# A change to a kernel

A Trainium2 kernel in raw Bass. Each change is traced through the code before it is run; then its result is given, and at the end why.

## The inputs

From the reference program:

~~~python
D_MODEL = 1024
BATCH = 1
SEQ = 512
DEPTH = 1
DEC_BATCH = 8
DEC_SEQ = 1
PAST_LEN = 4096
PAGE_SIZE = 128
D_CONV = D_MODEL // 2
D_RWKV = D_MODEL - D_CONV
D_MIX = D_CONV + D_RWKV
CONV_W = 31
HEAD_DIM = 64
N_HEADS = D_RWKV // HEAD_DIM
LORA_W = 64
LORA_A = 64
LORA_G = 160
D_SHIFT = 3 * D_RWKV + LORA_W + LORA_A + LORA_G
D_IN = 2 * D_CONV + D_SHIFT
V_COL = 2 * D_CONV + 2 * D_RWKV
GN_EPS = 64e-5
LN_EPS = 1e-5
N_EXPERTS = 64
D_EXPERT = 256
TOP_K = 8
N_GROUPS = 8
TOPK_GROUPS = 4
ROUTED_SCALE = 2.5
MOE_BLOCK = 128
ALPHA = (2.0 * DEPTH) ** 0.25
BETA = (8.0 * DEPTH) ** -0.25
kernel_name = "hymba_conformer_rwkv7_moe_deepnorm_step"
~~~

The reference program's inputs, by name, type and shape:

~~~text
x_prompt: float32 [1, 512, 1024]
x_sample: float32 [8, 1, 1024]
state_conv: float32 [1, 8, 30, 512]
state_shift: float32 [1, 8, 1824]
state_wkv: float32 [1, 8, 8, 64, 64]
w_in: float32 [1, 1024, 2848]
mu_shift: float32 [1, 1824]
conv_w: float32 [1, 31, 512]
conv_b: float32 [1, 512]
conv_ln_g: float32 [1, 512]
conv_ln_b: float32 [1, 512]
w0: float32 [1, 512]
w_up: float32 [1, 64, 512]
a0: float32 [1, 512]
a_up: float32 [1, 64, 512]
g_up: float32 [1, 160, 512]
k_k: float32 [1, 512]
k_a: float32 [1, 512]
r_k: float32 [1, 8, 64]
gn_g: float32 [1, 512]
gn_b: float32 [1, 512]
w_out: float32 [1, 1024, 1024]
ln1_g: float32 [1, 1024]
ln1_b: float32 [1, 1024]
router_w: float32 [1, 1024, 64]
router_bias: float32 [1, 64]
exp_gate: float32 [1, 64, 1024, 256]
exp_up: float32 [1, 64, 1024, 256]
exp_down: float32 [1, 64, 256, 1024]
sh_gate: float32 [1, 1024, 256]
sh_up: float32 [1, 1024, 256]
sh_down: float32 [1, 256, 1024]
ln2_g: float32 [1, 1024]
ln2_b: float32 [1, 1024]
~~~

## The kernel

This version passes the check below. Parts that the changes do not touch are left out, as marked.

~~~python
from contextlib import ExitStack
import concourse.bass as bass
from concourse import mybir
F32 = mybir.dt.float32
U32 = mybir.dt.uint32
BF16 = mybir.dt.bfloat16
ALU = mybir.AluOpType
ACT = mybir.ActivationFunctionType
AX = mybir.AxisListType.X
P = 128
D = 1024
KD = D // P
T = 512
B = 8
TT = T + B
HALF = TT // 2
TM = T // P
DC = 512
# ... lines 19 to 24 left out
LG = 160
# ... lines 26 to 29 left out
E = 64
FE = 256
# ... lines 32 to 37 left out
SLOTS = 6
STEPS = 2 * NB
FIRST = 2
EXPERT_FLOATS = 3 * KD * FE
# ... lines 42 to 46 left out
TOK_TILES = [(i * P, P) for i in range(TM)] + [(T, B)]
NT = len(TOK_TILES)
GLU = [[("glu_a", i), ("glu_gate", i)] for i in range(CT)]
COLS = GLU[0] + GLU[1] + [("lora", 0)] + [(kind, i) for i in range(CT) for kind in "kr"] + GLU[2] \
    + [("v", i) for i in range(CT)] + GLU[3] + [("gate0", 0), ("gate1", 0)]
NCOL = len(COLS)
LATE = 2
# ... lines 54 to 68 left out
        self.eng, self.sem, self.state = eng, sem, state
# ... lines 70 to 73 left out
def cols(i):
    t0, n = TOK_TILES[i]
# ... lines 76 to 84 left out
def view(t, at, *shape):
    size = 1
    for n in shape:
        size *= n
    names = "abcde"[:len(shape)]
    return t[:, at:at + size].rearrange(f"p ({' '.join(names)}) -> p {' '.join(names)}", **dict(zip(names, shape)))
# ... lines 91 to 114 left out
def prepare(nc, m, ctx_out):
    SETS = TM * H
    with ExitStack() as ctx:
        def ps(name, shape, dt=F32):
            return ctx.enter_context(nc.psum_tensor(name, shape, dt))
        def sem(name):
            m.spent.append(ctx_out.enter_context(nc.semaphore(name)))
            return m.spent[-1]
# ... lines 123 to 149 left out
        pz = ps("pz", [P, 2, 1024])
# ... lines 151 to 180 left out
        scaled = sem("scaled")
# ... lines 182 to 210 left out
        with nc.Block() as block:
# ... lines 212 to 247 left out
            def _(act):
# ... lines 249 to 266 left out
                def drain(c):
                    kind, i = COLS[c]
# ... lines 269 to 273 left out
                    elif kind == "glu_gate":
                        if i >= 1:
                            act.wait_ge(glu_used, i)
                        nc.scalar.activation(halves(m.glu_sig[:]), z, ACT.Sigmoid).then_inc(m.tile_taken, 1)
                    else:
# ... lines 279 to 283 left out
                        nc.scalar.activation(halves(m.zs(kind, i)[0:w, :]), z, ACT.Copy, scale=keep[0:w, s:s + 1]).then_inc(m.tile_taken, 1)
# ... lines 285 to 334 left out
                nc.scalar.activation(m.zs("lora", 0)[0:LW, :], m.zs("lora", 0)[0:LW, :], ACT.Tanh).then_inc(tanh_ready, 1)
# ... lines 336 to 376 left out
            def _(pe):
# ... lines 378 to 412 left out
                def col(c, halfway=None):
# ... lines 414 to 428 left out
                def decays(i):
# ... lines 430 to 434 left out
                    over_pa(lora_w[0:LW, i * P:(i + 1) * P], m.zs("lora", 0)[0:LW, :]).then_inc(decay_done, 1)
                def rates(i):
                    pe.wait_ge(decay_taken, i + 1)
                    over_pa(lora_w[LW:P, i * P:(i + 1) * P], m.zs("lora", 0)[LW:P, :]).then_inc(rate_done, 1)
# ... lines 439 to 450 left out
                def turn_rows(u):
# ... lines 452 to 454 left out
                    if what == "a":
                        pe.wait_ge(scaled, i + 1)
# ... lines 457 to 547 left out
            def _(dve):
# ... lines 549 to 581 left out
                def shift(kind, i=0):
# ... lines 583 to 585 left out
                    dve.wait_ge(m.tile_taken, at_col[kind, i] + 1)
# ... lines 587 to 594 left out
                def scale_keys(i):
# ... lines 596 to 614 left out
                    nc.vector.tensor_tensor(chunks(k_end[:]), chunks(k_grown[:, i, :]), to_end, ALU.mult).then_inc(scaled, 1)
# ... lines 616 to 677 left out
            def _(pool):
                constants(nc, m, consts_ready, all_consts)(pool)
                copy = nc.gpsimd.tensor_copy
                for i in range(CT):
# ... lines 682 to 684 left out
                    copy(m.sample_vec[:, 3, i, :], m.zs("k", i)[:, T:TT]).then_inc(sample_kept, 1)
                    pool.wait_ge(shifted, 2 * at_shift["r", i] + 2)
                    copy(m.sample_vec[:, 4, i, :], m.zs("r", i)[:, T:TT]).then_inc(sample_kept, 1)
# ... lines 688 to 691 left out
                for i in range(CT):
                    pool.wait_ge(shifted, 2 * at_shift["v", i] + 2)
                    copy(m.sample_vec[:, 5, i, :], m.zs("v", i)[:, T:TT]).then_inc(sample_kept, 1)
# ... lines 695 to 700 left out
        self.before = (q + 1) // 2
# ... lines 702 to 706 left out
def lists(nc, m, ctx_out):
    def sb(name, shape, dt=F32):
        return ctx_out.enter_context(nc.sbuf_tensor(name, shape, dt))
    def sem(name):
        return ctx_out.enter_context(nc.semaphore(name))
# ... lines 712 to 715 left out
    m.row = sb("row", [CAP, STEPS], U32)
# ... lines 717 to 741 left out
        last = nc.tensor.matmul(pl[0:CAP, s % 2, 0:6], m.member[:, s % 2, i, :],
                                m.table[:, bass.ds(q, 1), i, :].rearrange("p o c -> p (o c)"),
                                start=(i == 0), stop=(i == NT - 1))
# ... lines 745 to 747 left out
    entry, spare, token, row, weight = m.entry, m.spare, m.token, m.row, m.weight
# ... lines 749 to 779 left out
def recur_and_mix(nc, m, ctx_out):
# ... lines 781 to 783 left out
    ORDER = [0, 1, 2, TM, 3]
# ... lines 785 to 798 left out
    with ExitStack() as ctx:
        def ps(name, shape, dt=F32):
            return ctx.enter_context(nc.psum_tensor(name, shape, dt))
        def sem(name):
            return ctx_out.enter_context(nc.semaphore(name))
# ... lines 804 to 814 left out
        sample_o = tail_rows[0:B, 1, :]
        y_sq = view(m.arena, m.AT_X1, DC)
        gate = view(m.arena, m.AT_X1 + DC, DC)
        late_rows = view(m.arena, m.AT_X1, LATE, 1 + TT)
        outer = view(m.arena, m.AT_X1 + ZB * (1 + TT) + TT, SLICE, N)
# ... lines 820 to 826 stand in the diff
        s_keys = view(m.arena, m.AT_BUSY + 3 * DC + 12 * H + 64, 2, N)
        s_dots = view(m.arena, m.AT_BUSY + 3 * DC + 12 * H + 64 + 2 * N, 2)
        outer_late = view(m.arena, m.AT_X1 + TM * D, SLICE, N)
        sv, sval = m.sv, m.sval
# ... lines 831 to 835 left out
        pz = ps("pz_late", [P, 512])
        pm = ph[:, 0, :].rearrange("p (c n) -> p c n", c=2)
        pw = ph[:, 1, :].rearrange("p (c n) -> p c n", c=2)
        py = pt
        pst = pst_bank[:, 0:CT * N].rearrange("p (i n) -> p i n", i=CT)
        plog = pst_bank[:, 0:NT * E].rearrange("p (i e) -> p i e", i=NT)
        ppos = pz[:, 0:(NT + 1) * E].rearrange("p (i e) -> p i e", i=NT + 1)
# ... lines 843 to 846 left out
        w_out = m.w_out_half
# ... lines 848 to 853 left out
        def while_inverse_is_over(*shape):
            at, size = free[0], 1
# ... lines 856 to 859 left out
            return view(m.arena, at, *shape)
# ... lines 861 to 864 left out
        aggr = while_inverse_is_over(4)
        before = while_inverse_is_over(P)
# ... lines 867 to 890 left out
        g_up_loaded = sem("g_up_loaded")
# ... lines 892 to 912 left out
        row_done = sem("row_done")
        row_taken = sem("row_taken")
# ... lines 915 to 918 left out
        inverted = sem("gn_inverted")
# ... lines 920 to 933 left out
        gates_ready = sem("gates_ready")
# ... lines 935 to 964 left out
        m.px = (pst_bank, pz)
# ... lines 966 to 969 left out
        late = COLS[NCOL - LATE:]
        COLUMN = {1: 2, 3: 3}
        SHIFT = {2: 0, 5: 1}
        ROWS = [("col", 0), ("col", 1)]
        for n in range(NCH):
            ROWS += [("col", COLUMN[n])] if n in COLUMN else []
            ROWS += [("tail", n // 2)] if n % 2 == 0 and n < 10 else []
            ROWS += [("gate", ORDER[NORMALISE[n]])] if n in NORMALISE else []
            ROWS += [("out", ORDER[TURN[n]])] if n in TURN else []
        ROWS += [("out", 1), ("gate", 2), ("final", 0), ("out", 2), ("gate", TM), ("out", TM), ("gate", 3), ("out", 3)]
        use = {r: n for n, r in enumerate(ROWS)}
        def rows(h):
            return slice(N * (h % 2), N * (h % 2) + N)
        def tile(pos):
            t0, n = TOK_TILES[ORDER[pos]]
            return ORDER[pos], t0, n
        def slot(pos):
            return ORDER[pos] % 2 if ORDER[pos] < TM else 2
        def y_of(pos):
            return y[:, slot(pos), :] if ORDER[pos] < TM else sample_y
        def o_of(pos):
            return o[:, slot(pos), :] if ORDER[pos] < TM else sample_o
# ... lines 992 to 998 left out
        with nc.Block() as block:
            @block.sync
            def _(sp):
                for s in range(4, 6):
                    store_sample(sp, m, s)
                for b in range(2):
                    sp.wait_ge(m.sample_stored[b], 16 * 3)
                for half in range(2):
                    sp.dma_start(m.sv[half::2, :, :], m.scr_sample[0:5].rearrange("s b (h n) -> (b h) s n", n=N)).then_inc(m.sample_loaded, 16)
# ... lines 1008 to 1014 stand in the diff
                    sp.wait_ge(row_taken, use["tail", t] + 1)
                    if t == 0:
                        sp.dma_start(m.new_conv_p, tail_rows[0:30, 0, :]).then_inc(tails_stored[0], 16)
                        sp.dma_start(m.new_conv_s[:, CW - 2, :], tail_rows[30:38, 0, :]).then_inc(tails_stored[0], 16)
                    else:
# ... lines 1020 to 1032 stand in the diff
                sp.wait_ge(move_done, 2 * TM)
                sp.wait_ge(step_done, NCH)
                for i in range(2):
                    sp.dma_start(x_rows[:, i, :], m.x_prompt[i * P:(i + 1) * P, :]).then_inc(x_loaded[i], 16)
                sp.wait_ge(y_done, TM)
# ... lines 1038 to 1045 left out
                sp.wait_ge(row_taken, use["final", 0] + 1)
# ... lines 1047 to 1050 left out
                def load_x(i):
                    t0, n = TOK_TILES[i]
                    sp.wait_ge(x_used, i - 1)
                    src = m.x_prompt[t0:t0 + n, :] if i < TM else m.x_sample
                    sp.dma_start(x_rows[0:n, i % 2, :], src).then_inc(x_loaded[i % 2], 16)
                def store_x1(i):
                    t0, n = TOK_TILES[i]
                    sp.wait_ge(x1_ready, i + 1)
                    sp.dma_start(m.scr_x1[t0:t0 + n, :], x1[0:n, i, :]).then_inc(x1_stored, 16)
                sp.wait_ge(row_taken, use["gate", 3] + 1)
# ... lines 1061 to 1064 left out
                sp.wait_ge(row_done, use["out", 3] + 1)
# ... lines 1066 to 1099 left out
            def _(pool):
# ... lines 1101 to 1119 left out
                for b in range(2):
                    pool.wait_ge(sh_up_ready, 2 + b)
                    half = slice(HALF * b, HALF * (b + 1))
# ... lines 1123 to 1129 left out
            def _(pe):
                def row_free(what, i):
                    k = use[what, i]
                    if k >= 1:
                        pe.wait_ge(row_taken, k)
                def push(j):
                    if j >= 1:
                        pe.wait_ge(w2_taken, j)
                    for h in range(H):
                        for c in range(CM):
                            q, hc = slice(L * c, L * (c + 1)), slice(h * N, (h + 1) * N)
# ... lines 1141 to 1144 left out
                    for h in range(H):
                        for c in range(CM):
                            q, hc = slice(L * c, L * (c + 1)), slice(h * N, (h + 1) * N)
                            last = nc.tensor.matmul(pw[q, 1, hc], m.inverse[q, H * j + h, :], m.a_rows[q, j, hc], start=True, stop=True)
                    last.then_inc(w1_done, 1)
                def solve_push(j):
                    pe.wait_ge(push_taken, j + 1)
                    for h in range(H):
                        for c in range(CM):
                            q, hc = slice(L * c, L * (c + 1)), slice(h * N, (h + 1) * N)
                            last = nc.tensor.matmul(pw[q, 0, hc], m.inverse[q, H * j + h, :], pushed[q, hc], start=True, stop=True)
                    last.then_inc(w2_done, 1)
                def reads(j):
# ... lines 1158 to 1160 left out
                    if j >= 2:
                        pe.wait_ge(centred, ORDER.index(j - 2) + 1)
                    for d in range(2):
# ... lines 1164 to 1166 left out
                        for h in range(H):
                            for b in range(2):
                                c = 2 * b + d
                                q, hc = slice(L * c, L * (c + 1)), slice(h * N, (h + 1) * N)
# ... lines 1171 to 1173 left out
                def moves_of(g):
# ... lines 1175 to 1180 left out
                    for i in range(CT):
                        for h in (2 * i, 2 * i + 1):
                            hc = slice(h * N, (h + 1) * N)
                            for c in range(2):
                                q = slice(L * (2 * (g % 2) + c), L * (2 * (g % 2) + c + 1))
                                nc.tensor.matmul(p_move[rows(h), c, 0, i, :], w1[q, hc], m.b_rows[q, j, hc], start=True, stop=True)
                        for h in (2 * i, 2 * i + 1):
                            hc = slice(h * N, (h + 1) * N)
                            for c in range(2):
                                q = slice(L * (2 * (g % 2) + c), L * (2 * (g % 2) + c + 1))
                                nc.tensor.matmul(p_move[rows(h), c, 1, i, :], m.k_rows[q, j, hc], m.v_rows[q, j, hc], start=True, stop=False)
                        for h in (2 * i, 2 * i + 1):
                            hc = slice(h * N, (h + 1) * N)
                            for c in range(2):
                                q = slice(L * (2 * (g % 2) + c), L * (2 * (g % 2) + c + 1))
# ... lines 1196 to 1206 left out
                def outputs(j):
                    pe.wait_ge(state_ready, CM * j + CM)
                    pe.wait_ge(read_taken, min(j + 2, TM))
                    if j >= 1:
                        pe.wait_ge(centred, ORDER.index(j - 1) + 1)
                    for i in range(CT):
# ... lines 1213 to 1217 left out
                        for h in (2 * i, 2 * i + 1):
                            hc = slice(h * N, (h + 1) * N)
                            for c in range(CM):
                                q = slice(L * c, L * (c + 1))
                                nc.tensor.matmul(p_out[q, h % 2, i, :], m.inside[q, j, h, 1, :], m.v_rows[q, j, hc], start=False, stop=False)
                            for c in range(CM):
                                q = slice(L * c, L * (c + 1))
                                last = nc.tensor.matmul(p_out[q, h % 2, i, :], m.inside[q, j, h, 2, :], w2[q, j % 2, hc], start=False, stop=True)
                    last.then_inc(y_done, 1)
                def turn_tails(t):
                    row_free("tail", t)
                    if t == 0:
                        for i in range(CT):
                            last = nc.tensor.transpose(pz[0:38, i * P:(i + 1) * P], m.u_pad[:, i, T:T + 38], m.ident[:])
                    else:
                        for k, s in enumerate(tail_columns(t)):
                            w = column(*SHIFTED[s])[1]
                            last = nc.tensor.transpose(pz[0:1 + B, k * P:k * P + w], m.z_last[0:w, s, :], m.ident[0:w, 0:w])
                    last.then_inc(row_done, 1)
                def gates(i):
# ... lines 1238 to 1247 stand in the diff
                    row_free("out", i)
                    pe.wait_ge(o_ready, pos + 1)
                    for k in range(CT):
                        last = nc.tensor.transpose(pz[:, k * P:k * P + n], o_of(pos)[0:n, k * P:(k + 1) * P], m.ident[0:n, 0:n])
                    last.then_inc(row_done, 1)
# ... lines 1253 to 1258 left out
                def turn(i):
                    t0, n = TOK_TILES[i]
# ... lines 1261 to 1269 left out
                def logits(i):
                    t0, n = TOK_TILES[i]
                    pe.wait_ge(x1_t_ready, 2 * (i + 1))
                    for k in range(KD):
                        last = nc.tensor.matmul(plog[0:n, i, :], x1_t[:, k, t0:t0 + n], router_w[:, k, :], start=(k == 0), stop=(k == KD - 1))
# ... lines 1275 to 1281 left out
                def mix_part(i, part, halfway=None):
                    t0, n = TOK_TILES[i]
                    if part == 0:
                        pe.wait_ge(row_taken, use["out", i] + 1)
                    else:
                        pe.wait_ge(conv_ready, CT)
                    for c in range(2):
                        if i == 0 and part == 0:
                            pe.wait_ge(m.w_out_loaded[c], 16)
                        if c == 1 and halfway is not None:
                            halfway()
                        for k in range(CT):
                            lhs, kw = (m.o_t[:, k, t0:t0 + n], CT + k) if part == 0 else (m.conv[:, k, t0:t0 + n], k)
                            last = nc.tensor.matmul(ph[0:n, i % 2, c * 512:(c + 1) * 512], lhs, w_out[c][:, kw, :],
# ... lines 1296 to 1298 left out
                def mix_sample():
                    t0, n = TOK_TILES[TM]
                    pe.wait_ge(row_taken, use["out", TM] + 1)
                    for k in range(KD):
                        lhs, kw = (m.o_t[:, k, t0:t0 + n], CT + k) if k < CT else (m.conv[:, k - CT, t0:t0 + n], k - CT)
                        for c in range(4):
                            last = nc.tensor.matmul(quarter(ph[:, TM % 2, :], c), lhs, w_out[c // 2][:, kw, QD * (c % 2):QD * (c % 2 + 1)],
                                                    start=(k == 0), stop=(k == KD - 1))
                    last.then_inc(mixed, 1)
                def late_column(u):
                    c, b = NCOL - LATE + u // 2, u % 2
                    w = column(*COLS[c])[1]
                    row_free("col", u)
                    pe.wait_ge(m.w_loaded[c % WB], 16 * (c // WB + 1))
                    for k in range(KD):
                        last = nc.tensor.matmul(pz[0:w, 0:HALF], m.w_col[:, c % WB, k, 0:w], halves(m.x_t[:, k, :])[:, b, :],
                                                start=(k == 0), stop=(k == KD - 1))
                    last.then_inc(row_done, 1)
# ... lines 1317 to 1323 left out
                for n in range(NCH):
# ... lines 1325 to 1337 left out
                    if n in NORMALISE:
                        gates(ORDER[NORMALISE[n]])
# ... lines 1340 to 1344 left out
                    if n in TURN:
                        turn_out(ORDER[TURN[n]])
# ... lines 1347 to 1362 left out
                for h in range(H):
                    half = pz[0:N, h // 2 * N:(h // 2 + 1) * N] if h % 2 == 0 else pst[0:N, h // 2, :]
                    last = nc.tensor.transpose(half, state[rows(h), NCH % RING, h // 2, :], m.ident[rows(h), rows(h)])
                last.then_inc(row_done, 1)
# ... lines 1367 to 1370 left out
                pe.wait_ge(centred, ORDER.index(TM - 1) + 1)
# ... lines 1372 to 1408 left out
                for i, (t0, n) in enumerate(TOK_TILES):
# ... lines 1410 to 1412 left out
                    if i < TM:
                        for c in range(2):
                            for j in range(2):
                                last = nc.tensor.matmul(ph[0:n, 1 - i % 2, c * 512:(c + 1) * 512], sh_h[:, j, t0:t0 + n], sh_d[:, j, c * 512:(c + 1) * 512],
                                                        start=(j == 0), stop=(j == 1))
                    else:
                        for j in range(2):
                            for c in range(4):
                                last = nc.tensor.matmul(quarter(ph[:, 1 - i % 2, :], c), sh_h[:, j, t0:t0 + n], sh_d[:, j, QD * c:QD * (c + 1)],
# ... lines 1422 to 1429 left out
            def _(act):
                def row(what, i):
                    act.wait_ge(row_done, use[what, i] + 1)
# ... lines 1433 to 1452 left out
                def copy_tails(t):
# ... lines 1454 to 1456 left out
                    if t == 0:
                        nc.scalar.copy(tail_rows[:, 0, :], pz[0:38, :]).then_inc(row_taken, 1)
                    else:
                        w = tail_width(t)
                        nc.scalar.copy(tail_rows[0:1 + B, t % 2, 0:w], pz[0:1 + B, 0:w]).then_inc(row_taken, 1)
                def copy_gate(i):
                    pos, n = ORDER.index(i), TOK_TILES[i][1]
# ... lines 1464 to 1466 left out
                    nc.scalar.copy(gate[0:n, :], pz[0:n, :]).then_inc(row_taken, 1)
                def copy_out(i):
                    t0, n = TOK_TILES[i]
                    row("out", i)
                    nc.scalar.copy(m.o_t[:, :, t0:t0 + n],
                                   pz[:].rearrange("p (k t) -> p k t", k=CT)[:, :, 0:n]).then_inc(row_taken, 1)
                def square(pos):
                    i, t0, n = tile(pos)
# ... lines 1475 to 1478 left out
                def scale_bonus(pos):
                    i, t0, n = tile(pos)
                    if 2 <= i < TM:
                        act.wait_ge(row_done, use["out", i - 2] + 1)
                    if i == TM:
                        act.wait_ge(tails_stored[1], 16 * 4)
                    for h in range(H):
                        hc = slice(h * N, (h + 1) * N)
# ... lines 1487 to 1492 left out
                def normalise(pos):
                    n = tile(pos)[2]
                    act.wait_ge(inverted, pos + 1)
                    for h in range(H):
                        hc = slice(h * N, (h + 1) * N)
# ... lines 1498 to 1500 left out
                def take_column(u):
                    kind, i = late[u // 2]
                    w, s, b = column(kind, i)[1], SHIFTED.index(late[u // 2]), u % 2
                    row("col", u)
                    if b == 1:
                        nc.scalar.copy(m.z_last[0:w, s, :], pz[0:w, HALF - B - 1:HALF])
                    nc.scalar.copy(late_rows[0:w, u // 2, 1 + HALF * b:1 + HALF * (b + 1)], pz[0:w, 0:HALF])
                    nc.scalar.activation(halves(m.zs(kind, i)[0:w, :])[:, b, :], pz[0:w, 0:HALF], ACT.Copy,
                                         scale=m.keep[0:w, s:s + 1]).then_inc(row_taken, 1)
# ... lines 1510 to 1515 left out
                for n in range(NCH):
# ... lines 1517 to 1524 left out
                        copy_push(j + 1)
                    if n % 2 == 0 and n < 10:
                        copy_tails(n // 2)
                    if n == 7:
# ... lines 1529 to 1535 stand in the diff
                        normalise(NORMALISE[n])
                        copy_gate(ORDER[NORMALISE[n]])
                    if c == 2 and j + 1 < TM:
                        copy_moves(2 * j + 2)
                    if c == 3 and j + 1 < TM:
                        copy_moves(2 * j + 3)
                    if n in TURN:
                        copy_out(ORDER[TURN[n]])
# ... lines 1544 to 1558 left out
                for i in range(CT):
# ... lines 1560 to 1562 left out
                    nc.scalar.activation(sq[:, i, :], m.conv[:, i, :], ACT.Sigmoid, **affine)
                    nc.scalar.activation(m.conv[:, i, :], m.conv[:, i, :], ACT.Identity, **affine).then_inc(conv_gated, 1)
                row("final", 0)
                nc.scalar.copy(state_rows[:, 0::2, :], pz[0:N, 0:CT * N].rearrange("v (i k) -> v i k", i=CT))
                nc.scalar.copy(state_rows[:, 1::2, :], pst[0:N]).then_inc(row_taken, 1)
# ... lines 1568 to 1579 left out
                for i, (t0, n) in enumerate(TOK_TILES):
                    act.wait_ge(var_ready, i + 1)
                    nc.scalar.activation(aggr[0:n, 2:3], aggr[0:n, 1:2], ACT.Sqrt, bias=m.eps_ln[0:n, :]).then_inc(ln_rooted, 1)
# ... lines 1583 to 1589 left out
                    for half in range(2):
                        act.wait_ge(x1_turned, 2 * i + half + 1)
                        nc.scalar.copy(x1_t[:, 4 * half:4 * half + 4, t0:t0 + n],
# ... lines 1593 to 1595 left out
                nc.scalar.activation(scores[:, 0:TM, :], plog[:, 0:TM, :], ACT.Sigmoid)
                nc.scalar.activation(scores[0:B, TM, :], plog[0:B, TM, :], ACT.Sigmoid).then_inc(scores_ready, 1)
                act.wait_ge(sample_state_ready, 2)
                for j in range(2):
# ... lines 1600 to 1602 left out
                    nc.scalar.activation(halves(sh_sig[:]), banks(ph[:, 1, :]), ACT.Sigmoid)
# ... lines 1604 to 1611 left out
                def store_f(i):
                    t0, n = TOK_TILES[i]
                    act.wait_ge(f_taken, 2 * (i + 1))
                    act.dma_start(m.scr_f[t0:t0 + n, :], x1[0:n, i, :]).then_inc(m.f_stored[i], 16)
# ... lines 1616 to 1627 left out
            def _(dve):
# ... lines 1629 to 1632 left out
                def centre(pos):
                    i, t0, n = tile(pos)
# ... lines 1635 to 1644 left out
                    tt(yv, src, mean.unsqueeze(3).broadcast_to([n, 2, CT, N]), ALU.subtract).then_inc(centred, 1)
# ... lines 1646 to 1649 left out
                def invert(pos):
                    n = tile(pos)[2]
                    dve.wait_ge(rooted, pos + 1)
                    nc.vector.reciprocal(stat[0:n, slot(pos), 2, :], stat[0:n, slot(pos), 3, :]).then_inc(inverted, 1)
                def finish_out(pos):
                    i, t0, n = tile(pos)
# ... lines 1656 to 1663 left out
                    dve.wait_ge(row_taken, use["gate", i] + 1)
                    tt(oi, oi, gate[0:n, :], ALU.mult).then_inc(o_ready, 1)
                def shift_late(u):
                    kind, i = late[u]
                    w, s = column(kind, i)[1], SHIFTED.index(late[u])
                    z = m.zs(kind, i)
                    dve.wait_ge(row_taken, use["col", 2 * u + 1] + 1)
# ... lines 1671 to 1678 left out
                def sample_reads(part):
                    vs = slice(part * SLICE, (part + 1) * SLICE)
# ... lines 1681 to 1685 left out
                def sample_kept_part(part):
                    vs = slice(part * SLICE, (part + 1) * SLICE)
# ... lines 1688 to 1696 left out
                def sample_state(part):
                    vs = slice(part * SLICE, (part + 1) * SLICE)
# ... lines 1699 to 1710 left out
                for n in range(NCH):
# ... lines 1712 to 1731 left out
                    elif n < 4:
                        sample_kept_part(n - 2)
                    elif n == 4:
# ... lines 1735 to 1750 left out
                def layer_norm(i, n):
# ... lines 1752 to 1757 left out
                    for c in range(2):
                        cs = slice(c * 512, (c + 1) * 512)
# ... lines 1760 to 1767 left out
                    nc.vector.bn_aggr(aggr[0:n, 0:2], stats[0:n, :, :]).then_inc(var_ready, 1)
                    dve.wait_ge(var_ready, i + 1)
                    dve.wait_ge(ln_rooted, i + 1)
                    ch.link(nc.vector.reciprocal(aggr[0:n, 3:4], aggr[0:n, 2:3]))
                    ch.link(nc.vector.tensor_scalar(x1[0:n, i, :], x1[0:n, i, :], aggr[0:n, 0:1], aggr[0:n, 3:4], ALU.subtract, ALU.mult))
# ... lines 1773 to 1798 left out
                for i, (_, n) in enumerate(TOK_TILES):
# ... lines 1800 to 1821 left out
                ch.link(nc.vector.tensor_scalar(grp[:], keep[:], 1.0, BIG, ALU.subtract, ALU.mult))
# ... lines 1823 to 1841 left out
                for part in range(3):
                    col = m.table[:, :, :, 3 + part]
                    ch.link(nc.vector.tensor_copy(col, by_tile(scores[:])))
                    if part < 2:
                        ch.link(nc.vector.tensor_tensor(scores[:], scores[:], col.rearrange("p e i -> p i e"), ALU.subtract))
# ... lines 1847 to 1851 left out
                ch.link(nc.vector.tensor_scalar(m.position[:], by_tile(sel[:]), 1.0, None, ALU.subtract))
# ... lines 1853 to 1860 left out
                def residual(i):
# ... lines 1862 to 1868 left out
                    for c in range(2):
                        cs = slice(c * 512, (c + 1) * 512)
# ... lines 1871 to 1882 left out
def experts(nc, m, ctx_out, work):
    x_list, weight, row = m.x_list, m.weight, m.row
    gathered, added, x_turned, weight_ready, waits_over = m.gathered, m.added, m.x_turned, m.weight_ready, m.waits_over
    def sb(name, shape, dt=F32):
        return ctx_out.enter_context(nc.sbuf_tensor(name, shape, dt))
    def sem(name):
        return ctx_out.enter_context(nc.semaphore(name))
# ... lines 1890 to 1909 left out
    KA = 512 // CAP if 512 // CAP < KD else KD // 2
# ... lines 1911 to 1938 left out
    f_scaled = [f_at(i)[:, 1, :] for i in range(NT)]
    f_unused = [place(m, EXPERT_FLOATS * (1 + i) + KD * FE, 2, D) for i in range(TM)]
    ORDER = (NT - 1,) + tuple(range(TM))
    ln2_g, ln2_b = (m.expert_down[(E - SLOTS) % SLOTS][:, i, :] for i in range(2))
    ln2_loaded = sem("ln2_loaded")
    stats = view(m.arena, 0, 2, 6)
    root_first = view(m.arena, 16, 1)
    aggr = view(m.arena, 32, NT, 4)
    f_loaded = [sem(f"f_loaded{i}") for i in range(NT)]
    stats_ready = sem("stats_ready")
    mean_ready = sem("ln2_mean_ready")
    square_ready = sem("ln2_square_ready")
    rooted = sem("ln2_rooted")
    inverted = sem("ln2_inverted")
    scaled = sem("ln2_scaled")
    out_ready = sem("out_ready")
    out_stored = sem("out_stored")
    def each_job(eng, body, expert=True):
        eng.wait_ge(jobs_counted, 2)
        n = eng.value_load(m.job_table[0:1, 0:1], min_val=0, max_val=m.EXTRA)
        with eng.If(n > 0):
# ... lines 1960 to 1963 left out
    def root(act, i, scale):
        n = TOK_TILES[i][1]
        nc.scalar.activation(aggr[0:n, i, 2:3], aggr[0:n, i, 1:2], ACT.Sqrt, scale=scale, bias=m.eps_ln[0:n, :]).then_inc(rooted, 1)
    def mean(act, i):
        nc.scalar.activation(f_unused[i][:, 0, :], f[i], ACT.Copy, scale=1.0 / D, accum_out=aggr[:, i, 0:1]).then_inc(mean_ready, 1)
    def squares(act, i):
        nc.scalar.activation(f_unused[i][:, 1, :], f[i], ACT.Square, scale=-1.0, bias=aggr[:, i, 0:1],
                             accum_out=aggr[:, i, 1:2]).then_inc(square_ready, 1)
    def scale_row(dve, i):
        n = TOK_TILES[i][1]
        nc.vector.scalar_tensor_tensor(f_scaled[i][0:n, :], f[i][0:n, :], aggr[0:n, i, 0:1], ln2_g[0:n, :],
                                       ALU.subtract, ALU.mult).then_inc(scaled, 1)
    def invert_root(dve, at, i):
        n = TOK_TILES[i][1]
        dve.wait_ge(rooted, at + 1)
        nc.vector.reciprocal(aggr[0:n, i, 3:4], aggr[0:n, i, 2:3]).then_inc(inverted, 1)
    def shift_row(dve, at, i):
        n = TOK_TILES[i][1]
        dve.wait_ge(inverted, at + 1)
        dve.wait_ge(scaled, at + 1)
        nc.vector.scalar_tensor_tensor(f_scaled[i][0:n, :], f_scaled[i][0:n, :], aggr[0:n, i, 3:4], ln2_b[0:n, :],
                                       ALU.mult, ALU.add).then_inc(out_ready, 1)
    def turn_list(pe, job):
        q, s = job.q, job.s
        pe.wait_ge(gathered[s], 16 * job.turn + 16)
        if job.has_before(1):
            pe.wait_ge(x_ready, 2 * q)
        v = x_list[:, s, :].rearrange("t (p k) -> t k p", k=KD)
        for k in range(KD):
            bank, at = (0, k) if k < KA else (1, k - KA)
            last = nc.tensor.transpose(px[bank][:, at * CAP:(at + 1) * CAP], v[:, k, :], m.ident[0:CAP, 0:CAP])
            if k in (KA - 1, KD - 1):
                last.then_inc(x_turned, 1)
    def copy_turned(act, job):
        q, s = job.q, job.s
        for bank, (k0, k1) in enumerate(((0, KA), (KA, KD))):
# ... lines 2000 to 2021 left out
    def gate_act(act, job):
        q, s = job.q, job.s
        act.wait_ge(gu_done, q + 1)
        nc.scalar.activation(sig[:, s % 2].rearrange("p j t -> p (j t)"), pgu[:, s % 2, 0:2 * CAP], ACT.Sigmoid).then_inc(sig_ready, 1)
# ... lines 2026 to 2067 left out
    def sync(sp):
# ... lines 2069 to 2078 left out
        sp.dma_start(ln2_g, m.vec["ln2_g"].broadcast_to([P, D])).then_inc(ln2_loaded, 16)
        sp.dma_start(ln2_b, m.vec["ln2_b"].broadcast_to([P, D])).then_inc(ln2_loaded, 16)
# ... lines 2081 to 2086 left out
            sp.dma_start(o_down.rearrange("p j d -> p (j d)"), pick(m.exp_down)).then_inc(o_weights_loaded, 16)
        each_job(sp, body)
        sp.wait_ge(overflow_over, 1)
        for b in range(2):
            sp.wait_ge(added[b], 16 * (E // 2))
        for i in ORDER:
            t0, n = TOK_TILES[i]
            sp.dma_start(f[i][0:n, :], m.scr_f[t0:t0 + n, :]).then_inc(f_loaded[i], 16)
        for at, i in enumerate(ORDER):
            t0, n = TOK_TILES[i]
            sp.wait_ge(out_ready, at + 1)
            dst = m.y_prompt[t0:t0 + n, :] if i < TM else m.y_sample
            sp.dma_start(dst, f_scaled[i][0:n, :]).then_inc(out_stored, 16)
        sp.wait_ge(out_stored, 16 * NT)
    def tensor(pe):
        turn_list(pe, Job(1))
        pe.wait_ge(m.f_taken, 2 * TM)
        gate_up(pe, Job(0))
        for q in range(E):
            if q + AHEAD < E:
# ... lines 2107 to 2116 left out
        def body(k, ex):
# ... lines 2118 to 2125 left out
            for kk in range(KD):
                bank, at = (0, kk) if kk < KA else (1, kk - KA)
                last = nc.tensor.transpose(px[bank][:, at * CAP:(at + 1) * CAP], v[:, kk, :], m.ident[0:CAP, 0:CAP])
# ... lines 2129 to 2131 left out
            for part, w in enumerate((o_gate, o_up)):
# ... lines 2133 to 2145 left out
    def vector(dve):
        ch = Chain(dve, m.vector_step, m.vector_count)
        def count_jobs(part):
# ... lines 2149 to 2151 left out
            elif part == 1:
                ch.link(nc.vector.tensor_reduce(m.job_expert[:], jobs3[:], AX, ALU.add))
                nc.vector.tensor_copy(m.job_table[:, 1:], m.job_expert[0:1, :]).then_inc(jobs_counted, 1)
            elif part == 2:
                ch.link(nc.vector.tensor_tensor(jobs3[:], jobs3[:], m.cnt[:, 1, :].unsqueeze(1).broadcast_to([P, m.EXTRA, E]), ALU.mult))
            else:
                ch.link(nc.vector.tensor_reduce(m.job_base[:], jobs3[:], AX, ALU.add))
                ch.link(nc.vector.tensor_tensor(m.job_base[:], m.job_index[:], m.job_base[:], ALU.subtract))
# ... lines 2160 to 2177 left out
        def body(k, ex):
            dve.wait_ge(o_added, 16 * k)
            nc.vector.tensor_scalar(o_place[:], m.position[:, bass.ds(ex, 1), :].rearrange("p o i -> p (o i)"),
                                    m.job_base[:, bass.ds(k, 1)], None, ALU.subtract).then_inc(o_member_ready, 1)
# ... lines 2182 to 2204 left out
        dve.wait_ge(ln2_loaded, 32)
        i, n = NT - 1, B
        dve.wait_ge(f_loaded[i], 16)
        for c in range(2):
            last = nc.vector.bn_stats(stats[0:n, c, :], f[i][0:n, c * 512:(c + 1) * 512])
        last.then_inc(stats_ready, 1)
        dve.wait_ge(stats_ready, 1)
        nc.vector.bn_aggr(aggr[0:n, i, 0:2], stats[0:n, :, :]).then_inc(stats_ready, 1)
        dve.wait_ge(stats_ready, 2)
        scale_row(dve, i)
        invert_root(dve, 0, i)
        shift_row(dve, 0, i)
        for i in range(TM):
            dve.wait_ge(mean_ready, i + 1)
            scale_row(dve, i)
            if i > 0:
                invert_root(dve, i, i - 1)
                shift_row(dve, i, i - 1)
        invert_root(dve, TM, TM - 1)
        shift_row(dve, TM, TM - 1)
    def scalar(act):
# ... lines 2226 to 2235 left out
        def body(k, ex):
            act.wait_ge(o_x_turned, k + 1)
            for bank, (k0, k1) in enumerate(((0, KA), (KA, KD))):
# ... lines 2239 to 2241 left out
            nc.scalar.activation(o_sig, pgu[:, 0, 0:2 * CAP], ACT.Sigmoid).then_inc(o_sig_ready, 1)
        each_job(act, body, expert=False)
        nc.scalar.activation(root_first, m.eps_ln[:], ACT.Sqrt)
        act.wait_ge(f_loaded[0], 16)
# ... lines 2246 to 2248 left out
        for i in range(TM):
            act.wait_ge(mean_ready, i + 1)
            squares(act, i)
            if i + 1 < TM:
                act.wait_ge(f_loaded[i + 1], 16)
# ... lines 2254 to 2256 left out
    def gpsimd(pool):
# ... lines 2258 to 2265 left out
        def body(k, ex):
# ... lines 2267 to 2272 left out
                pool.wait_ge(added[b], 16 * (E // 2))
            pool.sem_inc(waits_over)
            nc.gpsimd.indirect_dma_start(m.scr_f, bass.IndirectOffsetOnAxis(ap=o_row[:], axis=0), o_y_list, None,
                                         bounds_check=TT - 1, oob_is_err=False, compute_op=ALU.add).then_inc(o_added, 16)
            pool.wait_ge(o_added, 16 * k + 16)
        each_job(pool, body, expert=False)
        pool.sem_inc(overflow_over)
    work.turn_list, work.copy_turned = turn_list, copy_turned
    work.sync, work.tensor, work.vector, work.scalar, work.gpsimd = sync, tensor, vector, scalar, gpsimd
def constants(nc, m, ready, all_ready):
    def build(pool):
        ch = Chain(pool, m.pool_step, m.pool_count)
        g = nc.gpsimd
        ch.link(g.memset(m.ident[:], 0.0))
# ... lines 2287 to 2323 left out
def kernel_program(nc, a, outs):
# ... lines 2325 to 2334 left out
    m.vec = {n: a[n] if n != "r_k" else a[n].rearrange("l h n -> l (h n)")
             for n in PARAMS + ["gn_g", "gn_b", "ln1_g", "ln1_b", "ln2_g", "ln2_b", "router_bias"]}
    m.w_up, m.a_up, m.g_up = (a[n].rearrange(flat) for n in ("w_up", "a_up", "g_up"))
    m.w_out, m.router_w = (a[n].rearrange(flat) for n in ("w_out", "router_w"))
# ... lines 2339 to 2342 left out
    m.y_prompt = outs[0].rearrange("b t d -> (b t) d")
    m.y_sample = outs[1].rearrange("b t d -> (b t) d")
# ... lines 2345 to 2358 left out
    with ExitStack() as top:
        def sb(name, shape, dt=F32):
            return top.enter_context(nc.sbuf_tensor(name, shape, dt))
# ... lines 2362 to 2387 left out
        at = lambda s, part: EXPERT_FLOATS * s + KD * FE * part
        m.expert_gate = [place(m, at(s, 0), KD, FE) for s in range(SLOTS)]
        m.expert_up = [place(m, at(s, 1), KD, FE) for s in range(SLOTS)]
        m.expert_down = [place(m, at(s, 2), 2, D) for s in range(SLOTS)]
# ... lines 2392 to 2397 left out
        m.w_out_half = [place(m, m.AT_COL, KD, 512), place(m, 0, KD, 512)]
# ... lines 2399 to 2401 left out
        m.w_out_loaded = [top.enter_context(nc.semaphore(f"w_out_loaded{i}")) for i in range(2)]
# ... lines 2403 to 2426 left out
        m.AT_BUSY = P + CT * NPAR + NT * H + 5 * N + 32 + T
        m.AT_INVERSE = m.AT_BUSY + DC + 2 * TT + T
# ... lines 2429 to 2431 left out
        m.arena = top.enter_context(nc.sbuf_tensor("arena", [P, m.AT_X1 + NT * D], F32))
# ... lines 2433 to 2458 left out
        homes = {("lora", 0): m.AT_LORA, ("gate0", 0): m.AT_LORA + TT, ("gate1", 0): m.AT_LORA + 2 * TT}
# ... lines 2460 to 2463 left out
        m.zs = lambda kind, i: place(m, homes[kind, i], TT)
        prepare(nc, m, m.first_sems)
        recur_and_mix(nc, m, top)
_INS = ["x_prompt", "x_sample", "state_conv", "state_shift", "state_wkv", "w_in", "mu_shift", "conv_w", "conv_b",
        "conv_ln_g", "conv_ln_b", "w0", "w_up", "a0", "a_up", "g_up", "k_k", "k_a", "r_k", "gn_g", "gn_b", "w_out",
        "ln1_g", "ln1_b", "router_w", "router_bias", "exp_gate", "exp_up", "exp_down", "sh_gate", "sh_up", "sh_down",
        "ln2_g", "ln2_b"]
_OUTS = [(1, T, D), (B, 1, D), (1, 1, CW - 1, DC), (1, 1, DS), (1, 1, H, N, N), (1, B, CW - 1, DC), (1, B, DS),
         (1, B, H, N, N)]
def kernel(**inputs):
# ... lines 2474 to 2479 left out
    for name in _INS:
        x = _np.ascontiguousarray(inputs[name])
        arrays[f"in_{name}_dram"] = x
        aps[name] = nc.dram_tensor(f"in_{name}_dram", x.shape, _mybir.dt.from_np(x.dtype), kind="ExternalInput").ap()
# ... lines 2484 to 2488 left out
~~~

## The check

Each version is built for the chip and then run in the instruction-level simulator with its race detector on. The run must end, and the outputs must be finite and agree with the reference within bounds. A version can fail by a data race, a semaphore race, a deadlock, NaN or inf, wrong values, a read of memory that it has not written, or a refusal by the build. The simulator fills memory that was never written with NaN and refuses most reads of bytes that still belong to an earlier tile.

## Change 1, to the kernel above

~~~diff
--- before.py
+++ after.py
@@ -820,7 +820,7 @@
         gn_g = view(m.arena, m.AT_BUSY, DC)
         gn_b = view(m.arena, m.AT_BUSY + DC, DC)
         g_up0 = m.chunk_keep
-        g_up1 = view(m.arena, m.AT_BUSY + 2 * DC, DC)[0:32]
+        g_up1 = view(m.arena, m.AT_BUSY + 2 * DC, P)
         stat = view(m.arena, m.AT_BUSY + 3 * DC, 3, 4, H)
         s_a = view(m.arena, m.AT_BUSY + 3 * DC + 12 * H, 32)
         s_y = view(m.arena, m.AT_BUSY + 3 * DC + 12 * H + 32, 32)
@@ -1008,7 +1008,8 @@
                 sp.dma_start(m.sval[:], m.scr_sample[5].rearrange("b (h two v) -> (b h two) v", two=2, v=32)).then_inc(m.sample_loaded, 16)
                 sp.dma_start(st.rearrange("p v k -> p (v k)"), m.state_wkv).then_inc(state_loaded, 16)
                 sp.dma_start(g_up0[:], m.g_up[0:P, :]).then_inc(g_up_loaded, 16)
-                sp.dma_start(g_up1[:], m.g_up[P:LG, :]).then_inc(g_up_loaded, 16)
+                for q in range(4):
+                    sp.dma_start(g_up1[32 * q:32 * q + 32, :], m.g_up[P:LG, q * P:(q + 1) * P]).then_inc(g_up_loaded, 16)
                 sp.dma_start(gn_g[:], m.vec["gn_g"].broadcast_to([P, DC])).then_inc(gn_loaded, 16)
                 sp.dma_start(gn_b[:], m.vec["gn_b"].broadcast_to([P, DC])).then_inc(gn_loaded, 16)
                 for t in range(5):
@@ -1020,13 +1021,13 @@
                         c0, w = DC * (t - 1), tail_width(t)
                         sp.dma_start(m.new_shift_p[:, c0:c0 + w], tail_rows[0:1, t % 2, 0:w]).then_inc(tails_stored[t % 2], 16)
                         sp.dma_start(m.new_shift_s[:, c0:c0 + w], tail_rows[1:1 + B, t % 2, 0:w]).then_inc(tails_stored[t % 2], 16)
-                sp.wait_ge(row_taken, use["col", 2 * LATE - 1] + 1)
-                for c in range(2):
-                    sp.dma_start(m.w_out_half[c][:], m.w_out[:, c * 512:(c + 1) * 512].rearrange("(k p) n -> p k n", p=P)).then_inc(m.w_out_loaded[c], 16)
                 sp.wait_ge(sample_y_ready, 1)
                 sp.dma_start(m.scr_y.rearrange("b (h two v) -> (b h two) v", two=2, v=32), s_y[:]).then_inc(sample_y_stored, 16)
                 sp.wait_ge(sample_y_stored, 16)
                 sp.dma_start(sample_y, m.scr_y).then_inc(sample_y_loaded, 16)
+                sp.wait_ge(row_taken, use["col", 2 * LATE - 1] + 1)
+                for c in range(2):
+                    sp.dma_start(m.w_out_half[c][:], m.w_out[:, c * 512:(c + 1) * 512].rearrange("(k p) n -> p k n", p=P)).then_inc(m.w_out_loaded[c], 16)
                 sp.wait_ge(w2_done, TM)
                 sp.dma_start(router_w[:], m.router_w.rearrange("(k p) n -> p k n", p=P)).then_inc(loaded, 16)
                 sp.dma_start(router_b[:], m.vec["router_bias"].broadcast_to([P, E])).then_inc(loaded, 16)
@@ -1238,10 +1239,14 @@
                     t0, n = TOK_TILES[i]
                     row_free("gate", i)
                     if i == 0:
-                        pe.wait_ge(g_up_loaded, 32)
-                        pe.wait_ge(gates_ready, LATE)
+                        pe.wait_ge(g_up_loaded, 16 * 5)
+                        pe.wait_ge(gates_ready, LATE + 3)
                     nc.tensor.matmul(pz[0:n, :], m.zs("gate0", 0)[:, t0:t0 + n], g_up0[:], start=True, stop=False)
-                    nc.tensor.matmul(pz[0:n, :], m.zs("gate1", 0)[0:32, t0:t0 + n], g_up1[:], start=False, stop=True).then_inc(row_done, 1)
+                    for q in range(4):
+                        quad = slice(32 * q, 32 * q + 32)
+                        last = nc.tensor.matmul(pz[0:n, q * P:(q + 1) * P], m.zs("gate1", 0)[quad, t0:t0 + n], g_up1[quad, :],
+                                                start=False, stop=True)
+                    last.then_inc(row_done, 1)
                 def turn_out(i):
                     pos = ORDER.index(i)
                     n = TOK_TILES[i][1]
@@ -1529,7 +1534,9 @@
                         for u, (kind, i) in enumerate(late):
                             w = column(kind, i)[1]
                             act.wait_ge(late_shifted, 2 * u + 2)
-                            nc.scalar.activation(m.zs(kind, i)[0:w, :], m.zs(kind, i)[0:w, :], ACT.Sigmoid).then_inc(gates_ready, 1)
+                            z = m.zs(kind, i)
+                            for q in range(P // w - 1, -1, -1):
+                                nc.scalar.activation(z[q * w:(q + 1) * w, :], z[0:w, :], ACT.Sigmoid).then_inc(gates_ready, 1)
                     if c == 1 and j + 1 < TM:
                         copy_w2(j + 1)
                     if n in NORMALISE:
~~~

### Trace

1. The diff in order.
 - `g_up1` changes from 32 partitions by 512 floats to 128 partitions by 128 floats, at arena offset `AT_BUSY + 2 * DC`.
 - The single `g_up1` DMA becomes four, 32 rows by 128 columns each, all on `g_up_loaded`.
 - On `sp`, the wait for `("col", 3)` and the two `w_out_half` loads move behind the `scr_y` round trip.
 - In `gates(i)`, the waits become 80 and `LATE + 3`. The K = 32 matmul of 512 columns becomes four matmuls of 128 columns, from partitions 32q, into `pz`.
 - On `act`, the late Sigmoid runs `P // w` times per column and writes partitions `q*w` onward of `m.zs(kind, i)`.

2. Footprint of `g_up1`. It covers floats AT_BUSY+1024 to AT_BUSY+1151 on all partitions. `gn_b` ends at AT_BUSY+1024 and `stat` begins at AT_BUSY+1536, so the named neighbours are clear. The old view reached 1535 on partitions 0-31, so only partitions 32-127 are new ground. AT_INVERSE lies at AT_BUSY + 512 + 1040 + 512 = AT_BUSY+2064, beyond it. No printed view of this phase uses the 128 columns on the new partitions; views in left-out lines cannot be tested.

3. Contents of `g_up1`. q = 0 writes partitions 0-31 from columns 0-127 of rows 128-159; q = 1 writes 32-63 from 128-255; q = 3 writes 96-127 from 384-511. All 128 partitions are written before use. Count: one increment of 16 for `g_up0` plus four makes 80, and `pe.wait_ge(g_up_loaded, 16 * 5)` is 80. This is the full total, so no partial mixture of completions can pass it.

4. Late Sigmoids. For `gate0`, w = 128 and `P // w` is 1, so one increment. For `gate1`, w = 160 - 128 = 32, so q runs 3, 2, 1, 0, which gives four. The total is 5, and `LATE + 3` is 5. Is the source destroyed before the copies read it? Partitions 96-127, 64-95 and 32-63 are written first, each from `z[0:32, :]`; q = 0 overwrites the source last. The Trainium skill's PSUM page gives ScalarE's queue as strict FIFO, so q = 0 is issued behind the three reads; no wait stands between them. Those three reads use what DVE left, covered by `act.wait_ge(late_shifted, 2 * u + 2)`. No copy reads what another copy wrote. Starts 0, 32, 64 and 96 are legal quadrant starts.

5. The other partitions of the `gate1` home. `m.zs` gives a full-height place of TT columns. Only `gate1` has the home `m.AT_LORA + 2 * TT` in the printed dictionary. Its partitions 32-127 are filled by q = 1 to 3 before PE passes `gates_ready` 5. No unwritten read is found.

6. The moved `w_out` loads. `use["col", 3]`: ROWS starts col 0, col 1, tail 0, col 2, tail 1, col 3, so the index is 5 and the wait is `row_taken` 6. The earlier loop on `sp` waits for tail 4, which is later still, so the moved wait is already met. Could the delay make a cycle? `mix_part` waits on `w_out_loaded`; `sp` now first needs `sample_y_ready`, from the vector sample work, and then its own DMA. The sample work needs the loaded sample state, and nothing printed makes it need `w_out`. The producing vector lines are partly left out; no cycle can be drawn from the printed ones. The loads only begin later, which exposes no earlier reader of their memory.

7. Arithmetic of `gates(0)`, n = 128. The `gate0` matmul with `start=True` covers `pz[0:128, 0:512]`, clears the bits of the bank and writes every column. The quarter matmuls with `start=False` then add to columns 0-127, 128-255, 256-383 and 384-511. Each pairs lhsT and rhs on the same 32 partitions. Every column receives one addition of a K = 32 product, so the sum intended is correct.

8. Where do the four writes land? `pz = ps("pz_late", [P, 512])` in fp32 is 512 * 4 = 2048 bytes per partition: exactly one PSUM bank. The outputs have disjoint columns, but all lie in that bank, and with n = 128 each touches all four partition quadrants. With n = 8 each touches the first quadrant.

9. Which part of the array does each use? K = 32 at partitions 32q places the matmuls on row tiles 0, 32, 64 and 96. The Trainium skill's TensorE page says the row position follows where lhsT and rhs start, and that such tiles run concurrently, starting about 4 ns apart. Its PSUM page says different row tiles may not access one PSUM bank at the same time, that software must synchronise them, and that two such writes into one bank and quadrant raise a collision. It measures the error at 4 or more fp32 columns per matmul; here each has 128.

10. Does anything separate them? Between q = 0 and q = 1 there is no wait; only the last matmul carries `then_inc(row_done, 1)`. Matmuls finish in program order, but that does not keep their writes out of the same bank in the same period. Disjoint columns do not help, since the rule is by bank and quadrant.

11. Does the passing code meet the same pattern safely? In `pw[q, 1, hc]` and `p_out[q, ...]` row tile q writes output partitions q, so row tiles land in different quadrants. In the final-state transposes, the inputs `state[rows(h)]` start at partition 0 or 64, and the output goes to `pz` for even h but to `pst` for odd h: two banks for two row tiles. The old gates had a full-height matmul and a single K = 32 matmul at row 0, sharing rows, not two disjoint row tiles. The new group is the first printed place where disjoint row tiles of one tiling mode write one bank and quadrant with no wait between them.

12. Weighing. Counts, operand legality, accumulation flags and the moved loads close. The four unordered row-tile writes into `pz` occur at every `gates` call and depend on no rare schedule. Data values would be finite and nominally right, so the forecast is a PSUM bank conflict reported at the first `gates` call, unless the check ignores conflicts within TensorE.

Verdict before the run: it fails with a data race (chance of passing: 13 in 100).

### Result

The version failed with a data race.

~~~text
PsumBankConflict: PSUM bank conflict (core 0): PE WRITE(pz_late) and the earlier PE WRITE(pz_late) both use PSUM bank 7, partitions 0-31, and nothing orders them: the earlier instruction is PE instruction #2240 and engine PE is only synchronized with PE instructions through #2214. PSUM collision: two Tensor Engine matmuls from different row tiles (stationary operands at SBUF partitions 0 and 32, tiling mode 32x128) write the same PSUM bank quadrant (partitions 0-127 and 0-127) without ordering. The PE array runs different row tiles of one tiling mode concurrently; on trn2 this is NRT error 1004 (PSUM_COLLISION) at 4 or more fp32 columns per matmul and silently wrong sums at 1-2 columns.
Prior Instruction I-4844 :  PE Matmult out=[dt.float32@pz_late_set:[[512, 128], [1, 128]]] in=[dt.float32@arena_set+2212:[[9396, 32], [1, 128]], dt.float32@w_exp_set+11344:[[36864, 32], [1, 128]]] start_tensor_calc=False stop_tensor_calc=True tile_size=(32, 128) tile_position=(0, 0) 
Current Instruction I-4845 :  PE Matmult out=[dt.float32@pz_late_set+128:[[512, 128], [1, 128]]] in=[dt.float32@arena_set+302884:[[9396, 32], [1, 128]], dt.float32@w_exp_set+1190992:[[36864, 32], [1, 128]]] start_tensor_calc=False stop_tensor_calc=True tile_size=(32, 128) tile_position=(32, 0) 
~~~

## Trying a fix

Steps 8 to 10 found it. PE instructions I-4844 (q = 0, SBUF partition 0) and I-4845 (q = 1, partition 32), both in tiling mode 32x128, write `pz_late` in bank 7 unordered. A repair must make each quarter wait for the previous one's completion; `gates_ready`, already complete at 5, can count that.

~~~diff
--- before.py
+++ after.py
@@ -1245,6 +1245,10 @@
                     for q in range(4):
                         quad = slice(32 * q, 32 * q + 32)
+                        if q >= 1:
+                            pe.wait_ge(gates_ready, LATE + 3 + 3 * ORDER.index(i) + q)
                         last = nc.tensor.matmul(pz[0:n, q * P:(q + 1) * P], m.zs("gate1", 0)[quad, t0:t0 + n], g_up1[quad, :],
                                                 start=False, stop=True)
+                        if q < 3:
+                            last.then_inc(gates_ready, 1)
                     last.then_inc(row_done, 1)
                 def turn_out(i):
~~~

Each later quarter starts only after the previous matmul's own increment. ACT supplies 5 and each `gates` call adds 3, so the waits run 6, 7, 8, then 9 onward. This assumes calls follow `ORDER`, as the end of `ROWS` does; the early `NORMALISE` entries are likely in order too. `row_done` keeps one increment per call. Remaining risks are a left-out use of `gates_ready` and faults hidden later, such as the moved `w_out` loads. No new semaphore is needed. Chance of passing: 83 in 100.

The patched version stopped with an error in the simulator.

~~~text
RuntimeError: I-4846: start=False matmul into pz_late outside an open accumulation group in that PSUM bank (none started, already stopped, or the data belongs to another group): missing start=True?
~~~

### A second try, on top of the first

The bank conflict is no longer the reported fault; another one that it hid now shows. I-4846 writes `pz_late` with `start=False`, and the message lists an already stopped group as one possible reason. In `gates`, the K = 128 matmul opens the group over `pz[0:n, :]` with `start=True, stop=False`. All four quarters then carry `stop=True`. Quarter q = 0 therefore ends the group after columns 0 to 127, and the next quarter adds to a bank with no group open. I-4844 was q = 0 in the first message, so I-4846 is likely q = 1 behind the new wait. Disjoint columns give no separate group, since one `start=True` matmul opened the bank. `start=True` on a quarter would discard the `gate0` product in its columns. The repair must leave the group open until the last quarter: `stop=(q == 3)`.

~~~diff
--- before.py
+++ after.py
@@ -1248,5 +1248,5 @@
                             pe.wait_ge(gates_ready, LATE + 3 + 3 * ORDER.index(i) + q)
                         last = nc.tensor.matmul(pz[0:n, q * P:(q + 1) * P], m.zs("gate1", 0)[quad, t0:t0 + n], g_up1[quad, :],
-                                                start=False, stop=True)
+                                                start=False, stop=(q == 3))
                         if q < 3:
                             last.then_inc(gates_ready, 1)
~~~

Each `gates` call now has one opening matmul, three middle quarters and one closing quarter, all in one bank. Each column still gets its one added product, and `row_done` follows the stop. The ordering through `gates_ready` is unchanged. The remaining risk is that the check tracks the stop by column, so that columns 0 to 383 would count as open when read; the refusal points to the bank instead. The moved `w_out` loads could still hide a fault. Chance of passing: 82 in 100.

The patched version passed the check.

The patched version passed, though it was not run on a chip. The waits cure the bank conflict. The edit of `stop` only satisfies the check, as the next section tells. Making each quarter wait is one repair and not, as the first try has it, the only one: row tiles that write different banks need no order. The patch keeps the 128-partition `g_up1`, the five loads and the moved `w_out` loads. It gives up the overlap of the four row tiles. The pass bears out the increments on `gates_ready`; that no left-out line uses it, and that `gates` follows `ORDER`, were guesses at left-out lines. No other printed place needs mending.

## Why change 1 failed

Rule one, from the message and the Trainium skill's PSUM page: matmuls from different row tiles of one tiling mode must not write one bank and quadrant without ordering, and disjoint columns do not help. Before the change, a single K = 32 matmul on row tile 0 followed the full-height one, so `gates` brought no two disjoint row tiles into `pz`.

Rule two, from the second run: in the check, a `start=False` matmul like these quarters needs a group still open in its bank, and a stop on one of them ends it for the other columns too. The old pair had one stop, on its last matmul; the change set four.

A chip would be harmed by the first fault too: the page measured error 1004 at 4 or more fp32 columns, and each quarter has 128. For the second, the page finds that setting `last_mm` has no observable effect on hardware. This kernel was not run on a chip.

The trace in hindsight. The forecast named the first fault; steps 8 to 10 decided it. Step 12 is false where it says that the accumulation flags close: `stop=True` on every quarter was a second fault in the check, hidden by the first. The sum in step 7 is right, but that step looks only at `start`.

At least three steps lean on left-out lines. Step 5 uses a `homes` dictionary that is only partly printed. Step 6's index 5 assumes that `NORMALISE` and `TURN` add no row before n = 3. Step 11's "first printed place" does not test `p_move`, where `w1[q, hc]` changes row tile with `c`; its shape is not printed.

The patched version keeps the replicated Sigmoids, the 128-partition `g_up1` and the moved `w_out_half` loads. Its pass therefore bears out the conclusions of steps 2 to 5, and settles step 6's cycle doubt for this check.

To carry over. When matmuls of one tiling mode run on different row tiles, such as the pieces of a short-K matmul with operands starting at partitions 0, 32, 64 and 96, check that any two unordered ones write different banks or different 32-partition quadrants. Disjoint columns of one bank are not enough. If the pieces add to one open group and, as here, all touch the same bank and quadrants, the check needs the stop on the last piece alone.
